# A change to a kernel

A Trainium2 kernel in Tile for eight cores. Each change is traced through the code before it is run; then its result is given, and at the end why.

## The inputs

From the reference program:

~~~python
D_MODEL = 1024
BATCH = 1
SEQ = 128
DEPTH = 2
DEC_BATCH = 1
DEC_SEQ = 1024
PAST_LEN = 128
GRID_W = 64
N_MIXERS = 2
N_HYENA = (DEPTH + 1) // 2
N_ATTN = DEPTH // 2
N_HEADS = 8
HEAD_DIM = D_MODEL // (2 * N_HEADS)
V_DIM = 2 * HEAD_DIM
ROPE_THETA = 10000.0
ROT_FREQS = HEAD_DIM // 4
Q_BLOCK = 128
HYENA_ORDER = 2
SHORT_W = 3
EMB_BANDS = 16
EMB_DIM = 1 + 2 * EMB_BANDS
FILTER_HIDDEN = 64
DECAY_TARGET = 1e-2
DECAY_PCT_SHORT = 0.3
DECAY_PCT_LONG = 1.5
D_FF = 2816
EPS = 1e-6
kernel_name = "hyena_diffattn_prefix_dit_step"
_drawn_inputs = setup_float32
def setup_float32(seed: int = 0) -> dict:
    key = jax.random.key(0)
    ks = iter(jax.random.split(key, 40))
    D = D_MODEL
    def nrm(shape, s):
        return jax.random.normal(next(ks), shape, jnp.float32) * s
    return {
        "x_prompt": nrm((BATCH, SEQ, D), 1.0),
        "x_sample": nrm((DEC_BATCH, DEC_SEQ, D), 1.0),
        "cache_k": nrm((DEC_BATCH, N_ATTN, N_HEADS, PAST_LEN, V_DIM), 1.0),
        "cache_v": nrm((DEC_BATCH, N_ATTN, N_HEADS, PAST_LEN, V_DIM), 1.0),
        "c": nrm((DEC_BATCH, D), 1.0),
        "c_ctx": nrm((D,), 1.0),
        "w_ada": nrm((DEPTH, D, 6 * D), 0.5 * D ** -0.5),
        "b_ada": nrm((DEPTH, 6 * D), 0.01),
        "norm_w": 1.0 + nrm((DEPTH, 4, D), 0.05),
        "hy_w_in": nrm((N_HYENA, D, 3 * D), D ** -0.5),
        "hy_b_in": nrm((N_HYENA, 3 * D), 0.01),
        "hy_w_short": nrm((N_HYENA, SHORT_W, 3 * D), SHORT_W ** -0.5),
        "hy_b_short": nrm((N_HYENA, 3 * D), 0.01),
        "hy_f_w1": nrm((N_HYENA, EMB_DIM, FILTER_HIDDEN), EMB_DIM ** -0.5),
        "hy_f_b1": nrm((N_HYENA, FILTER_HIDDEN), 0.1),
        "hy_f_freq": 1.0 + nrm((N_HYENA, FILTER_HIDDEN), 0.05),
        "hy_f_w2": nrm((N_HYENA, FILTER_HIDDEN, FILTER_HIDDEN), FILTER_HIDDEN ** -0.5),
        "hy_f_b2": nrm((N_HYENA, FILTER_HIDDEN), 0.1),
        "hy_f_w3": nrm((N_HYENA, FILTER_HIDDEN, 2 * D), FILTER_HIDDEN ** -0.5),
        "hy_d_bias": nrm((N_HYENA, D), 0.5),
        "hy_w_out": nrm((N_HYENA, D, D), D ** -0.5),
        "hy_b_out": nrm((N_HYENA, D), 0.01),
        "at_w_qkv": nrm((N_ATTN, D, 3 * D), D ** -0.5),
        "at_w_out": nrm((N_ATTN, D, D), D ** -0.5),
        "at_lambda_q1": nrm((N_ATTN, HEAD_DIM), 0.1),
        "at_lambda_k1": nrm((N_ATTN, HEAD_DIM), 0.1),
        "at_lambda_q2": nrm((N_ATTN, HEAD_DIM), 0.1),
        "at_lambda_k2": nrm((N_ATTN, HEAD_DIM), 0.1),
        "at_subln": 1.0 + nrm((N_ATTN, V_DIM), 0.05),
        "ffn_w_up": nrm((DEPTH, D, 2 * D_FF), D ** -0.5),
        "ffn_w_dw": nrm((DEPTH, 3, 2 * D_FF), 3 ** -0.5),
        "ffn_b_dw": nrm((DEPTH, 2 * D_FF), 0.01),
        "ffn_w_down": nrm((DEPTH, D_FF, D), D_FF ** -0.5),
    }
def setup_float32(seed=0):
    import zlib
    import numpy as np
    out = dict(_drawn_inputs(seed))
    spreads = {}
    factors = {'cache_k': 2.743,
     'hy_b_in': 8.0,
     'hy_b_short': 7.797,
     'hy_f_freq': 3.536,
     'hy_b_out': 62.226,
     'at_lambda_q1': 8.0,
     'at_lambda_k1': 8.0,
     'at_subln': 17.127,
     'ffn_b_dw': 8.0}
    for name, (base, spread) in spreads.items():
        noise = np.random.default_rng([zlib.crc32(name.encode()), seed]).standard_normal(out[name].shape)
        drawn = base * np.exp(spread * noise) if base else spread * noise
        out[name] = __import__('jax').numpy.asarray(drawn.astype(out[name].dtype))
    for name, factor in factors.items():
        out[name] = (out[name] * factor).astype(out[name].dtype)
    return out
def setup_inputs():
    return {k: jnp.asarray(v).astype(jnp.bfloat16) for k, v in setup_float32(0).items()}
~~~

## The kernel

This version passes the check below. Parts that the changes do not touch are left out, as marked.

~~~python
import math
import numpy as np
import ml_dtypes
import concourse.bass as bass
from concourse import mybir
from contextlib import ExitStack
BF = mybir.dt.bfloat16
F32 = mybir.dt.float32
ALU = mybir.AluOpType
AF = mybir.ActivationFunctionType
AX = mybir.AxisListType
G8 = [list(range(8))]
ALL = ("core_a", "core_b", "hbm")
EPS = 1e-6
NCH = 352
JW = (128, 128, 96)
def input_shard_spec():
    return {
        "x_prompt": (None, ALL, None),
# ... lines 20 to 27 stand in the diff
    return np.ascontiguousarray(np.asarray(a, np.float64).astype(np.float32).astype(ml_dtypes.bfloat16))
def _consts():
    c = {}
    def zt(L):
        t = np.linspace(0.0, 1.0, L)[:, None]
        w = 2.0 * math.pi * np.arange(L)[:, None] / L
        bands = np.linspace(1e-4, 15, 16)
        return np.concatenate([t, np.cos(bands * w), -np.sin(bands * w)], axis=-1)
    c["zT"] = np.ascontiguousarray(np.concatenate([zt(1024), zt(128)], 0).T.astype(np.float32))
# ... lines 37 to 39 left out
    dec = lambda L: np.exp(-np.linspace(0.0, 1.0, L)[:, None] * deltas)
    c["decay"] = _bf(np.concatenate([dec(1024), dec(128)], 0))
    t = np.arange(1024)
    ph = (np.outer(t, t) % 2048) * (2 * math.pi / 2048)
    C, S = np.cos(ph), np.sin(ph)
    c["dftc"] = _bf(C)
    c["dfts"] = _bf(S)
# ... lines 47 to 56 left out
    c["dftx"] = _bf(np.concatenate([S0t, M0, Cp, Sp, Sp.T], 1))
    sc = np.zeros((128, 6), np.float32)
    sc[:, 0] = 2.0 / 2048
    sc[:, 1] = 2.0 / 2048
    sc[0, 0] = 1.0 / 2048
    sc[0, 1] = 0.0
    sc[:, 2] = 2.0 / 256
    sc[:, 3] = 2.0 / 256
    sc[0, 2] = 1.0 / 256
    sc[0, 3] = 0.0
    c["sc"] = sc
    r = np.repeat(np.arange(16), 64).astype(np.float64)
# ... lines 69 to 73 left out
    c["rope"] = _bf(np.concatenate([np.tile(cos.T, (2, 1)), np.tile(sin.T, (2, 1))], 1))
    R = np.zeros((128, 128))
    for i in range(128):
        if i % 32 < 16:
            R[i, i + 16] = -1.0
        else:
            R[i, i - 16] = 1.0
    c["misc"] = _bf(np.concatenate([np.eye(128), np.full((128, 128), 1.0 / 1024), np.full((128, 128), 1.0 / 128), R.T, np.ones((128, 128))], 1))
    return c
def kernel(tc, ins, outs):
    nc = tc.nc
    V, S, P, T, SP = nc.vector, nc.scalar, nc.gpsimd, nc.tensor, nc.sync
    lam_init = 0.8 - 0.6 * math.exp(-0.3)
    K = {k: nc.inline_tensor(v, name="cst_" + k) for k, v in _consts().items()}
    pid = nc.partition_id()
    es = ExitStack()
    pp = es.enter_context(tc.sbuf_pool(name="pers", bufs=1))
    big = es.enter_context(tc.psum_pool(name="big", bufs=2))
    sm = es.enter_context(tc.psum_pool(name="sm", bufs=2))
    def bigt():
# ... lines 94 to 168 stand in the diff
    sc_bf = pp.tile([128, 2, 8], BF, name="sc_bf")
    S.activation(sc_bf[:].rearrange("p a b -> p (a b)"), ps[:], AF.Silu)
    ps = smt((128, 8, 128), BF)
    for m in range(8):
        T.transpose(ps[:, m, :], xr[:, m * 128:(m + 1) * 128], ident)
    V.tensor_copy(x32[:, :, 0:128], ps[:])
    ps = smt((128, 8, 16), BF)
    for m in range(8):
        T.transpose(ps[:, m, :], xpr[:, m * 128:(m + 1) * 128], ident[0:16, 0:16])
    V.tensor_copy(x32[:, :, 128:144], ps[:])
    VT = pp.tile([128, 128], F32, name="VT")
    ps = smt((128, 128), BF)
    T.transpose(ps[:], va[:], ident)
    V.tensor_copy(VT[:], ps[:])
    rstd = pp.tile([128, 144], F32, name="rstd")
    sq = pp.tile([128, 8, 144], BF, name="sq")
    def stats(src_sq, eps_out):
        ps = smt((128, 144))
        for m in range(8):
            T.matmul(ps[:], on1024, src_sq[:, m, :], start=(m == 0), stop=(m == 7))
        S.activation(eps_out[:], ps[:], AF.Sqrt, bias=epst[:])
# ... lines 190 to 222 stand in the diff
    def modulate_and_gather(l, hb):
        A, B = AB[:, l, hb, 0], AB[:, l, hb, 1]
        with tc.collective(replica_groups=G8, shared_outs=[hx[0][:], hx[1][:]], sems=2) as cc:
            rs = cc.sems
            for i in range(2):
                mm = slice(4 * i, 4 * i + 4)
                V.tensor_tensor(xn[:, mm], x32[:, mm], rstd[:].unsqueeze(1).to_broadcast([128, 4, 144]), op=ALU.mult)
                for m in range(4 * i, 4 * i + 4):
                    V.tensor_scalar(hb_[:, m, 0:128], xn[:, m, 0:128], A[:, m, 0:1], B[:, m, 0:1], op0=ALU.mult, op1=ALU.add)
                    S.activation(hb_[:, m, 128:144], xn[:, m, 128:144], AF.Identity, bias=B[:, m, 1:2], scale=A[:, m, 1:2])
                cc.remote_dma_broadcast_einops(hx[i][:].rearrange("p r k n -> p r (k n)"), hb_[:, mm].rearrange("p k n -> p (k n)"),
                                               remote_sem=rs[i], repeat="R p f -> S p R f")
            for i in range(2):
# ... lines 236 to 248 stand in the diff
    def yview(y2):
        return [t[:].rearrange("p (b n) -> p b n", b=3)[:, 0:2, 0:288].rearrange("p b (i n) -> p b i n", n=144) for t in y2]
    def yslot(y2, m):
        o = ((m % 4) // 2) * 512 + (m % 2) * 144
        return y2[m // 4][:, o:o + 144]
    def post(l, hb, y2):
        Gt = AB[:, l, hb, 2]
        yv = yview(y2)
        for i in range(2):
            S.activation(ysq[:, 4 * i:4 * i + 4].rearrange("p (b i) n -> p b i n", b=2), yv[i], AF.Square)
        stats(ysq, rstd2)
        for i in range(2):
            for c, (a, b) in enumerate(((0, 128), (128, 144))):
                V.tensor_tensor(yg[:, 4 * i:4 * i + 4, a:b].rearrange("p (b i) n -> p b i n", b=2), yv[i][:, :, :, a:b],
                                Gt[:, 4 * i:4 * i + 4, c].rearrange("p (b i) -> p b i", b=2).unsqueeze(3).to_broadcast([128, 2, 2, b - a]), op=ALU.mult)
        for i in range(2):
            mm = slice(4 * i, 4 * i + 4)
            V.tensor_tensor(yg[:, mm], yg[:, mm], rstd2[:].unsqueeze(1).to_broadcast([128, 4, 144]), op=ALU.mult)
            V.tensor_tensor(x32[:, mm], x32[:, mm], yg[:, mm], op=ALU.add)
            S.activation(sq[:, mm], x32[:, mm], AF.Square)
    modulate_and_gather(0, 0)
    VB = pp.tile([128, 3, 16], F32, name="VB")
    for j in range(3):
        ps = smt((128, 16), BF)
        T.transpose(ps[0:JW[j], :], vb[:, j * 128:j * 128 + JW[j]], ident[0:16, 0:16])
        V.tensor_copy(VB[0:JW[j], j, :], ps[0:JW[j], :])
    VD = pp.tile([64, 8], F32, name="VD")
    ps = smt((128, 8), BF)
    T.transpose(ps[0:64, 0:7], vd[0:7, :], ident[0:7, 0:7])
    V.tensor_copy(VD[:, 0:7], ps[0:64, 0:7])
# ... lines 279 to 290 stand in the diff
            ps = smt()
            T.matmul(ps[0:64, 0:b - a], wl, rhs[:, a:b], start=True, stop=True)
            S.activation(argt[:, a:b], ps[0:64, 0:b - a], AF.Identity, bias=fb[:, bcol:bcol + 1], scale=VD[:, 1:2])
        V.tensor_scalar(redt[:], argt[:], 1.0 / (2 * math.pi), MAGIC, op0=ALU.mult, op1=ALU.add)
        V.tensor_scalar(redt[:], redt[:], MAGIC, -2 * math.pi, op0=ALU.subtract, op1=ALU.mult)
        V.tensor_tensor(redt[:], redt[:], argt[:], op=ALU.add)
        V.tensor_scalar(redt[:], redt[:], 3.14159, -3.14159, op0=ALU.min, op1=ALU.max)
# ... lines 298 to 314 stand in the diff
        for i in range(n):
            t = t0 + i
            T.matmul(ps[:, i * 256:(i + 1) * 256], hidf[:, t * 128:(t + 1) * 128], w3c[:, 0, :], start=True, stop=False)
            T.matmul(ps[:, i * 256:(i + 1) * 256], hidb[:, t * 128:(t + 1) * 128], w3c[:, 1, :], start=False, stop=True)
        V.tensor_tensor(hpm[:, t0:t0 + n], ps[:, 0:n * 256].rearrange("p (t a n) -> p t a n", t=n, a=2),
                        dec[:, t0:t0 + n].unsqueeze(2).to_broadcast([128, n, 2, 128]), op=ALU.mult)
    S0v = dX[:, 0:1024].rearrange("p (t n) -> p t n", t=8)
    M0v = dX[:, 1024:2048]
    Cp, Spf, Mp = dX[:, 2048:2176], dX[:, 2176:2304], dX[:, 2304:2432]
    kA = hyp.tile([128, 9, 128], BF, name="kA")
    kB = hyp.tile([128, 9, 128], BF, name="kB")
    kA2 = hyp.tile([128, 2, 128], BF, name="kA2")
    def dft(src, use_s0):
        for which in range(2):
            for g in range(2):
                ps = smt()
                for i in range(4):
                    kc = g * 4 + i
                    for t in range(8):
                        if which == 0:
                            w = dC[:, t, kc * 128:(kc + 1) * 128]
                        elif kc == 0 and use_s0:
                            w = S0v[:, t, :]
                        else:
                            w = dS[:, t, kc * 128:(kc + 1) * 128]
                        T.matmul(ps[:, i * 128:(i + 1) * 128], w, src(t, which), start=(t == 0), stop=(t == 7))
                yield which, g, ps
    for which, g, ps in dft(lambda t, w: hpm[:, t, w, :], False):
        dst = (kA, kB)[which]
        if g == 0:
            S.activation(dst[:, 0, :], ps[:, 0:128], AF.Copy, scale=scv[:, which:which + 1])
            S.activation(dst[:, 1:4, :], ps[:, 128:512].rearrange("p (a n) -> p a n", n=128), AF.Copy, scale=2.0 / 2048)
        else:
            S.activation(dst[:, 4:8, :], ps[:].rearrange("p (a n) -> p a n", n=128), AF.Copy, scale=2.0 / 2048)
    ps = smt()
    T.matmul(ps[:, 0:128], Cp, hpm[:, 8, 0, :], start=True, stop=True)
    T.matmul(ps[:, 128:256], Spf, hpm[:, 8, 1, :], start=True, stop=True)
    S.activation(kA[:, 8, :], ps[:, 0:128], AF.Copy, scale=scv[:, 2:3])
    S.activation(kB[:, 8, :], ps[:, 128:256], AF.Copy, scale=scv[:, 3:4])
    V.tensor_copy(kA2[:, 0, :], kA[:, 0, :])
    V.tensor_copy(kA2[:, 1, :], kA[:, 8, :])
    ps = smt()
    for t in range(8):
        T.matmul(ps[0:1, 0:128], S0v[:, t, 0:1], hpm[:, t, 0, :], start=(t == 0), stop=(t == 7))
# ... lines 359 to 366 stand in the diff
        hmm(ps, lambda k: w_in[:, k, s * 128:(s + 1) * 128], list(range(8)), True, True)
        xb = hyp.tile([128, 1154], BF, name="xb", tag="xb", bufs=2)
        S.activation(xb[:, 0:128], ps[:, 382:510], AF.Identity, bias=VT[:, 65 + s:66 + s])
# ... lines 370 to 376 stand in the diff
        V.tensor_copy(u[:, 1153:1154], uf[:, 1153:1154])
        U.append(u)
# ... lines 379 to 385 stand in the diff
    V.tensor_copy(un[:, 0:4], ps[:, 0:4])
    V.tensor_copy(un[:, 4:8], ps[:, 4:8])
# ... lines 388 to 395 stand in the diff
    T.matmul(ps[:, 0:128], Cp, un[:, 8, :], start=True, stop=True)
    T.matmul(ps[:, 128:256], Spf, un[:, 8, :], start=True, stop=True)
    S.activation(ur[:, 8, :], ps[:, 0:128], AF.Copy)
# ... lines 399 to 406 stand in the diff
    V.tensor_tensor(t3[:], ur[:], kB[:], op=ALU.mult)
    V.tensor_tensor(qq[:, 1:8], us[:, 1:8], kA[:, 1:8], op=ALU.mult)
    V.tensor_tensor(qq[:, 0], us[:, 0], kA2[:, 0], op=ALU.mult)
    V.tensor_tensor(qq[:, 8], us[:, 8], kA2[:, 1], op=ALU.mult)
    V.tensor_tensor(qq[:], qq[:], t3[:], op=ALU.add)
    a2i = [pp.tile([128, 8, 144], BF, name=f"a2i{j}") for j in range(3)]
    a2o = [pp.tile([128, 8, 144], BF, name=f"a2o{j}") for j in range(3)]
    V.memset(a2i[2][96:128], 0.0)
    def a2a(cc, sem, j):
        cc.remote_dma_broadcast_einops(a2o[j][:], a2i[j][:], remote_sem=sem, rearrange="R p S f -> S p R f")
    with tc.collective(replica_groups=G8, shared_outs=[a2o[0][:]], sems=1) as cc:
        ps = bigt()
        for q in range(2):
            o = ps[:, 512 + q * 512:1024 + q * 512]
            for k in range(8):
                T.matmul(o, re[:, k, :], dC[:, k, q * 512:(q + 1) * 512], start=(k == 0), stop=False)
            for k in range(8):
                m = M0v[:, q * 512:(q + 1) * 512] if k == 0 else dS[:, k, q * 512:(q + 1) * 512]
                T.matmul(o, qq[:, k, :], m, start=False, stop=(k == 7))
        T.matmul(ps[:, 382:510], re[:, 8, :], Cp, start=True, stop=False)
        T.matmul(ps[:, 382:510], qq[:, 8, :], Mp, start=False, stop=True)
        yt = hyp.tile([128, 1154], BF, name="yt", tag="xb", bufs=2)
        V.scalar_tensor_tensor(yt[:, 0:128], uu[:, 0:128], VT[:, 64:65], ps[:, 382:510], op0=ALU.mult, op1=ALU.add)
        V.scalar_tensor_tensor(yt[:, 130:1154], uu[:, 130:1154], VT[:, 64:65], ps[:, 512:1536], op0=ALU.mult, op1=ALU.add)
        V.tensor_tensor(a2i[0][:, :, 128:144], yt[:, 0:128].rearrange("p (r n) -> p r n", n=16), u0[:, 0:128].rearrange("p (r n) -> p r n", n=16), op=ALU.mult)
        V.tensor_tensor(a2i[0][:, :, 0:128], yt[:, 130:1154].rearrange("p (r n) -> p r n", n=128), u0[:, 130:1154].rearrange("p (r n) -> p r n", n=128), op=ALU.mult)
# ... lines 433 to 446 stand in the diff
            for k in range(8):
                T.matmul(yslot(y2, m), w[:, k, m * 128:(m + 1) * 128], a2o[0][:, k, :], start=(k == 0), stop=(k == 7 and bias is None))
            if bias is not None:
                T.matmul(yslot(y2, m), bias[:, m * 128:(m + 1) * 128], ones[0:1, 0:72].unsqueeze(1).to_broadcast([1, 2, 72]), start=False, stop=True)
# ... lines 451 to 471 stand in the diff
                M = JW[j]
                pg, pv = bigt(), bigt()
                V.memset(pg[:, 510:512], 0.0)
                V.memset(pv[:, 510:512], 0.0)
# ... lines 476 to 482 stand in the diff
                else:
                    hmm(pg, lg, list(range(8)), True, True)
                    hmm(pv, lv, list(range(8)), True, True)
# ... lines 486 to 499 stand in the diff
                a2a(cc, cc.sems[j], j)
# ... lines 501 to 515 stand in the diff
    on32 = atp.tile([64, 128], F32, name="on32")
    V.memset(on32[:], 1.0)
    ps = smt((128, 2))
    T.matmul(ps[:], on32[:], lamt[:], start=True, stop=True)
    lame = atp.tile([128, 3], F32, name="lame")
    S.activation(lame[:, 0:2], ps[:], AF.Exp)
    V.tensor_tensor(lame[:, 2:3], lame[:, 1:2], lame[:, 0:1], op=ALU.subtract)
    V.tensor_scalar(lame[:, 2:3], lame[:, 2:3], -lam_init, None, op0=ALU.add)
    subw = atp.tile([128, 1], F32, name="subw")
    V.tensor_scalar(subw[:], VT[:, 80:81], 1.0 - lam_init, None, op0=ALU.mult)
    kT = atp.tile([128, 1280], BF, name="kT")
    qT = atp.tile([128, 1152], BF, name="qT")
    ps = smt((128, 128), BF)
    T.transpose(ps[:], ckr[:], ident)
# ... lines 530 to 536 stand in the diff
        t1 = atp.tile([128, 1024], BF, name="rt1", tag="rt1")
        V.tensor_tensor(t1[:], raw[:], rope[:, 0, :], op=ALU.mult)
        for q in range(2):
            p2 = smt()
            T.matmul(p2[:], RT, raw[:, q * 512:(q + 1) * 512], start=True, stop=True)
            t2_ = atp.tile([128, 512], BF, name="rt2", tag="rt2", bufs=2)
            V.tensor_tensor(t2_[:], p2[:], rope[:, 1, q * 512:(q + 1) * 512], op=ALU.mult)
            V.tensor_tensor(dst[:, o + q * 512:o + (q + 1) * 512], t1[:, q * 512:(q + 1) * 512], t2_[:], op=ALU.add)
    kvn = atp.tile([128, 256], BF, name="kvn")
    for g in range(2):
        ps = smt()
        for i in range(4):
            r = g * 4 + i
            for k in range(8):
                T.matmul(ps[:, i * 128:(i + 1) * 128], hx[k // 4][:, r, k % 4, 0:128], wq[:, k, 256:384], start=(k == 0), stop=(k == 7))
        S.activation(Vn[:, 1 + g * 4:5 + g * 4, :], ps[:].rearrange("p (a n) -> p a n", n=128), AF.Copy)
    ps = smt()
    for k in range(8):
        T.matmul(ps[:, 0:128].rearrange("p (r n) -> p r n", n=16), wq[:, k, 256:384], hx[k // 4][:, :, k % 4, 128:144], start=(k == 0), stop=(k == 7))
    vxT = atp.tile([128, 128], BF, name="vxT")
    S.activation(vxT[:], ps[:, 0:128], AF.Copy)
    ps = smt((128, 128), BF)
    T.transpose(ps[:], vxT[:], ident)
    V.tensor_copy(kvn[:, 128:256], ps[:])
    V.tensor_copy(Vn[:, 9, :], kvn[:, 128:256])
    ps = smt((128, 128), BF)
    T.transpose(ps[:], kT[:, 1152:1280], ident)
    V.tensor_copy(kvn[:, 0:128], ps[:])
    kva = atp.tile([128, 8, 256], BF, name="kva", tag="rope")
    with tc.collective(replica_groups=G8, shared_outs=[kva[:]], sems=1) as cc:
        cc.remote_dma_broadcast_einops(kva[:], kvn[:], remote_sem=cc.sems[0], repeat="R p f -> S p R f")
        cc.wait_inc(cc.sems[0], 16, acquire=[kva[:]])
    SP.dma_start(outs[2][0, 0].rearrange("h p d -> p h d"), kva[:, :, 0:128])
    SP.dma_start(outs[3][0, 0].rearrange("h p d -> p h d"), kva[:, :, 128:256])
    def softmax_parts(qcols, kcols, nk):
        Pt, D = [], []
        for s in range(2):
# ... lines 574 to 577 left out
            st = atp.tile([128, 4], F32, name="st", tag="st", bufs=4)
            V.reduce_max(st[:, 0:1], ps[:, 0:nk], axis=AX.X)
            V.tensor_scalar(st[:, 1:2], st[:, 0:1], -0.125, None, op0=ALU.mult)
            p = atp.tile([128, 1152], BF, name="pt", tag="pt", bufs=4)
            S.activation(p[:, 0:nk], ps[:, 0:nk], AF.Exp, bias=st[:, 1:2], scale=0.125, accum_out=st[:, 2:3])
            V.reciprocal(st[:, 3:4], st[:, 2:3])
            d = atp.tile([128, 128], BF, name="dg", tag="dg", bufs=4)
            if s == 0:
                V.tensor_scalar(d[:], ident, st[:, 3:4], None, op0=ALU.mult)
            else:
                V.tensor_scalar(d[:], ident, st[:, 3:4], lame[:, 2:3], op0=ALU.mult, op1=ALU.mult)
            Pt.append(p)
            D.append(d)
        return Pt, D
    def combine(Pt, D, PT, qo, nb):
        for g in range(0, nb, 4):
            n = min(4, nb - g)
            ps = smt()
# ... lines 596 to 599 left out
            src = ps[:, 0:n * 128].rearrange("p (a n) -> p a n", n=128)
            if g == 0:
                V.tensor_copy(PT[:, g:g + n, qo:qo + 128], src)
            else:
                S.activation(PT[:, g:g + n, qo:qo + 128], src, AF.Copy)
# ... lines 605 to 614 left out
    with tc.collective(replica_groups=G8, shared_outs=[a2o[0][:]], sems=1) as cc:
# ... lines 616 to 627 left out
        ps = smt()
        T.matmul(ps[:, 0:128], Vn[:, 9, :], PT[:, 0, 0:128], start=True, stop=True)
        subln(ps[:, 0:128], 128, a2i[0][:, :, 128:144])
        a2a(cc, cc.sems[0], 0)
        cc.wait_inc(cc.sems[0], 16, acquire=[a2o[0][:]])
# ... lines 633 to 639 left out
    ps = smt((128, 8, 128), BF)
# ... lines 641 to 643 left out
    ps = smt((16, 8, 128), BF)
# ... lines 645 to 649 left out
    with tc.collective(replica_groups=G8, shared_outs=[hx[0][:], hx[1][:], xpa[0][:], xpa[1][:]], sems=4) as cc:
        for i in range(2):
            cs = slice(512 * i, 512 * i + 512)
            cc.remote_dma_broadcast_einops(xa[i], xo[:, cs], remote_sem=cc.sems[2 * i], repeat="R p f -> S p R f")
            cc.remote_dma_broadcast_einops(xpa[i][:], xpo[:, cs], remote_sem=cc.sems[2 * i + 1], repeat="R p f -> S p R f")
        for i in range(2):
            cc.wait_inc(cc.sems[2 * i], 16, acquire=[hx[i][:]])
            cc.wait_inc(cc.sems[2 * i + 1], 16, acquire=[xpa[i][:]])
# ... lines 658 to 662 left out
~~~

## The check

Each version is built for the chip and then run in the instruction-level simulator with its race detector on. The run must end, and the outputs must be finite and agree with the reference within bounds. A version can fail by a data race, a semaphore race, a deadlock, NaN or inf, wrong values, a read of memory that it has not written, or a refusal by the build. The simulator fills memory that was never written with NaN and refuses most reads of bytes that still belong to an earlier tile. Tile gives a tile its slot at its first write; tiles of one tag take their slots in the order in which the code first writes them, while other ready work may be reordered; a deadlock over slots is found when the kernel is built.

## Change 1, to the kernel above

~~~diff
--- before.py
+++ after.py
@@ -20,8 +20,6 @@
         "x_sample": (None, ALL, None),
         "cache_k": (None, None, ALL, None, None),
         "cache_v": (None, None, ALL, None, None),
-        "w_ada": (None, None, ALL),
-        "b_ada": (None, ALL),
         "hy_d_bias": (None, ALL),
     }
 def _bf(a):
@@ -94,75 +92,90 @@
         return big.tile([128, 1536], F32, name="bigp", tag="bigp")
     def smt(shape=(128, 512), dt=F32):
         return sm.tile(list(shape), dt, name="smp", tag="smp")
-    misc = pp.tile([128, 640], BF, name="misc")
-    SP.dma_start(misc[:], K["misc"][:, :])
-    ident, on1024, on128, RT, ones = (misc[:, i * 128:(i + 1) * 128] for i in range(5))
+    def dep(d, on):
+        tc.add_manual_dep(d.ins, on.ins.name, mybir.DependencyInfo(mybir.DependencyClass.Sync, mybir.DependencyReason.DATA), reason="load window")
+        return d
+    ep_ = tc.sbuf_pool(name="early", bufs=1, side="right")
+    ep = ep_.__enter__()
     hy = tc.sbuf_pool(name="hy", bufs=1)
     hyp = hy.__enter__()
+    vc = pp.tile([16, 128], BF, name="vc")
+    misc = pp.tile([128, 640], BF, name="misc")
+    ident, on1024, on128, RT, ones = (misc[:, i * 128:(i + 1) * 128] for i in range(5))
     epst = pp.tile([128, 1], F32, name="epst")
     V.memset(epst[:], EPS)
-    xr = hyp.tile([128, 1024], BF, name="xr")
-    xpr = hyp.tile([16, 1024], BF, name="xpr")
-    vc = pp.tile([16, 128], BF, name="vc")
+    va = pp.tile([128, 128], BF, name="va")
+    V.memset(va[:], 0.0)
+    wadaA = ep.tile([128, 8, 256], BF, name="wadaA")
+    xr = ep.tile([128, 1024], BF, name="xr")
+    xpr = ep.tile([16, 1024], BF, name="xpr")
+    wada = lambda l: ins["w_ada"][l].rearrange("(k p) n -> p k n", p=128)
     S.dma_start(vc[0:8, :], ins["c"].rearrange("o (k p) -> (o k) p", p=128))
     S.dma_start(vc[8:16, :], ins["c_ctx"].rearrange("(k p) -> k p", p=128))
+    SP.dma_start(misc[:], K["misc"][:, :])
+    SP.dma_start(wadaA[:], wada(0)[:, :, bass.ds(pid * 256, 256)])
     SP.dma_start(xr[:], ins["x_sample"][0])
     S.dma_start(xpr[:], ins["x_prompt"][0])
-    va = pp.tile([128, 128], BF, name="va")
-    V.memset(va[:], 0.0)
+    P.dma_start(va[81:83, :], ins["b_ada"][0].rearrange("(j p) -> j p", p=128)[bass.ds(pid * 2, 2), :])
     P.dma_start(va[0:64, :], ins["norm_w"].rearrange("l j (m p) -> (l j m) p", p=128))
-    P.dma_start(va[81:93, :], ins["b_ada"].rearrange("l (j p) -> (l j) p", p=128))
-    wada = hyp.tile([128, 8, 768], BF, name="wada0")
-    SP.dma_start(wada[:], ins["w_ada"][0].rearrange("(k p) n -> p k n", p=128))
-    vd = pp.tile([8, 64], BF, name="vd")
-    P.dma_start(vd[0:1, :], ins["hy_f_b1"][:, :])
-    P.dma_start(vd[1:2, :], ins["hy_f_freq"][:, :])
-    P.dma_start(vd[2:3, :], ins["hy_f_b2"][:, :])
-    for i, n in enumerate(["at_lambda_q1", "at_lambda_q2", "at_lambda_k1", "at_lambda_k2"]):
-        P.dma_start(vd[3 + i:4 + i, :], ins[n][:, :])
-    V.memset(vd[7:8, :], 0.0) if False else None
-    fw = hyp.tile([64, 128], BF, name="fw")
-    P.dma_start(fw[0:33, 0:64], ins["hy_f_w1"][0])
-    P.dma_start(fw[0:64, 64:128], ins["hy_f_w2"][0])
-    w3 = hyp.tile([64, 2, 128], BF, name="w3")
-    P.dma_start(w3[:], ins["hy_f_w3"][0].rearrange("j (s q) -> j s q", s=2)[:, :, bass.ds(pid * 128, 128)])
-    zT = hyp.tile([33, 1152], F32, name="zT")
-    S.dma_start(zT[:], K["zT"][:, :])
-    P.dma_start(va[64:65, :], ins["hy_d_bias"][:, :])
+    P.dma_start(va[83:87, :], ins["b_ada"][0].rearrange("(j p) -> j p", p=128)[bass.ds(pid * 4 + 16, 4), :])
+    P.dma_start(va[87:93, :], ins["b_ada"][1].rearrange("(j p) -> j p", p=128)[bass.ds(pid * 6, 6), :])
     P.dma_start(va[65:68, :], ins["hy_b_in"][0].rearrange("(s q) -> s q", s=3)[:, bass.ds(pid * 128, 128)])
     P.dma_start(va[68:77, :], ins["hy_w_short"][0].rearrange("t (s q) -> (t s) q", s=3)[:, bass.ds(pid * 128, 128)])
     P.dma_start(va[77:80, :], ins["hy_b_short"][0].rearrange("(s q) -> s q", s=3)[:, bass.ds(pid * 128, 128)])
-    P.dma_start(va[80:81, :], ins["at_subln"][:, :])
+    S.dma_start(va[64:65, :], ins["hy_d_bias"][:, :])
+    S.dma_start(va[80:81, :], ins["at_subln"][:, :])
+    fw = ep.tile([64, 128], BF, name="fw")
+    S.dma_start(fw[0:33, 0:64], ins["hy_f_w1"][0])
+    S.dma_start(fw[0:64, 64:128], ins["hy_f_w2"][0])
+    vd = pp.tile([8, 64], BF, name="vd")
+    S.dma_start(vd[0:1, :], ins["hy_f_b1"][:, :])
+    S.dma_start(vd[1:2, :], ins["hy_f_freq"][:, :])
+    S.dma_start(vd[2:3, :], ins["hy_f_b2"][:, :])
+    zT = ep.tile([33, 1152], F32, name="zT", tag="zT")
+    SP.dma_start(zT[:], K["zT"][:, :])
+    w3 = ep.tile([64, 2, 128], BF, name="w3")
+    P.dma_start(w3[:], ins["hy_f_w3"][0].rearrange("j (s q) -> j s q", s=2)[:, :, bass.ds(pid * 128, 128)])
+    scv = pp.tile([128, 6], F32, name="scv")
+    P.dma_start(scv[:], K["sc"][:, :])
+    dec = ep.tile([128, 9, 128], BF, name="dec")
+    SP.dma_start(dec[:], K["decay"].rearrange("(t p) n -> p t n", p=128)[:, :, bass.ds(pid * 128, 128)])
+    dC = hyp.tile([128, 8, 1024], BF, name="dC")
+    dS = hyp.tile([128, 8, 1024], BF, name="dS")
+    dX = hyp.tile([128, 2432], BF, name="dX")
+    def load4(t, src):
+        for q in range(4):
+            SP.dma_start(t[:, 2 * q:2 * q + 2], src.rearrange("(k p) n -> p k n", p=128)[:, 2 * q:2 * q + 2])
+    load4(dC, K["dftc"])
+    load4(dS, K["dfts"])
+    SP.dma_start(dX[:], K["dftx"][:, :])
+    w_in = hyp.tile([128, 8, 384], BF, name="w_in")
+    for s in (2, 1, 0):
+        SP.dma_start(w_in[:, :, s * 128:(s + 1) * 128], ins["hy_w_in"][0].rearrange("(k p) n -> p k n", p=128)[:, :, bass.ds(pid * 128 + s * 1024, 128)])
+    wadaB = ep.tile([128, 8, 512], BF, name="wadaB")
+    wadaC = pp.tile([128, 8, 1024], BF, name="wadaC", tag="wo")[:, :, 0:768]
+    for q in range(2):
+        SP.dma_start(wadaB[:, 4 * q:4 * q + 4], wada(0)[:, 4 * q:4 * q + 4, bass.ds(pid * 512 + 2048, 512)])
+    for q in range(2):
+        SP.dma_start(wadaC[:, 4 * q:4 * q + 4], wada(1)[:, 4 * q:4 * q + 4, bass.ds(pid * 768, 768)])
     bout = pp.tile([1, 1024], BF, name="bout")
     P.dma_start(bout[:], ins["hy_b_out"][:, :])
-    scv = pp.tile([128, 6], F32, name="scv")
-    S.dma_start(scv[:], K["sc"][:, :])
+    for i, n in enumerate(["at_lambda_q1", "at_lambda_q2", "at_lambda_k1", "at_lambda_k2"]):
+        P.dma_start(vd[3 + i:4 + i, :], ins[n][:, :])
     vb = pp.tile([16, 352], BF, name="vb")
     for l in range(2):
         P.dma_start(vb[l * 8:l * 8 + 6, :], ins["ffn_w_dw"][l].rearrange("t (h q) -> (t h) q", h=2)[:, bass.ds(pid * NCH, NCH)])
         P.dma_start(vb[l * 8 + 6:l * 8 + 8, :], ins["ffn_b_dw"][l].rearrange("(h q) -> h q", h=2)[:, bass.ds(pid * NCH, NCH)])
-    w_in = hyp.tile([128, 8, 384], BF, name="w_in")
-    for s in range(3):
-        SP.dma_start(w_in[:, :, s * 128:(s + 1) * 128], ins["hy_w_in"][0].rearrange("(k p) n -> p k n", p=128)[:, :, bass.ds(pid * 128 + s * 1024, 128)])
-    dec = hyp.tile([128, 9, 128], BF, name="dec")
-    SP.dma_start(dec[:], K["decay"].rearrange("(t p) n -> p t n", p=128)[:, :, bass.ds(pid * 128, 128)])
-    dC = hyp.tile([128, 8, 1024], BF, name="dC")
-    dS = hyp.tile([128, 8, 1024], BF, name="dS")
-    dX = hyp.tile([128, 2432], BF, name="dX")
-    SP.dma_start(dC[:], K["dftc"].rearrange("(k p) n -> p k n", p=128))
-    SP.dma_start(dX[:], K["dftx"][:, :])
-    SP.dma_start(dS[:], K["dfts"].rearrange("(k p) n -> p k n", p=128))
-    wada1 = hyp.tile([128, 8, 768], BF, name="wada1", tag="wada0")
-    SP.dma_start(wada1[:], ins["w_ada"][1].rearrange("(k p) n -> p k n", p=128))
     wo = [None, None]
-    wo[0] = pp.tile([128, 8, 1024], BF, name="wo", tag="wo")
-    SP.dma_start(wo[0][:], ins["hy_w_out"][0].rearrange("(k p) n -> p k n", p=128))
     def load_up(l):
         t = pp.tile([128, 8, 704], BF, name="wup", tag="wup")
+        ds = []
         for s in range(2):
-            SP.dma_start(t[:, :, s * NCH:(s + 1) * NCH], ins["ffn_w_up"][l].rearrange("(k p) n -> p k n", p=128)[:, :, bass.ds(pid * NCH + s * 2816, NCH)])
-        return t
-    wup = [load_up(0), None]
+            for q in range(2):
+                ds.append(SP.dma_start(t[:, 4 * q:4 * q + 4, s * NCH:(s + 1) * NCH], ins["ffn_w_up"][l].rearrange("(k p) n -> p k n", p=128)[:, 4 * q:4 * q + 4, bass.ds(pid * NCH + s * 2816, NCH)]))
+        return t, ds
+    wup = [load_up(0)[0], None]
+    wo[0] = pp.tile([128, 8, 1024], BF, name="wo", tag="wo")
     x32 = pp.tile([128, 8, 144], F32, name="x32")
     ps = smt((128, 16), BF)
     T.transpose(ps[:], vc[:], ident[0:16, 0:16])
@@ -190,33 +203,36 @@
         V.reciprocal(eps_out[:], eps_out[:])
     S.activation(sq[:], x32[:], AF.Square)
     stats(sq, rstd)
-    mymod = pp.tile([128, 2, 12], F32, name="mymod")
-    mods = pp.tile([128, 2, 8, 12], F32, name="mods")
-    def ada(l, w):
-        ps = smt((128, 12))
-        for j in range(6):
-            for k in range(8):
-                T.matmul(ps[:, 2 * j:2 * j + 2], w[:, k, j * 128:(j + 1) * 128], sc_bf[:, :, k], start=(k == 0), stop=(k == 7))
-        V.tensor_tensor(mymod[:, l, :].rearrange("p (j s) -> p j s", s=2), ps[:].rearrange("p (j s) -> p j s", s=2),
-                        VT[:, 81 + 6 * l:87 + 6 * l].unsqueeze(2).to_broadcast([128, 6, 2]), op=ALU.add)
-        with tc.collective(replica_groups=G8, shared_outs=[mods[:, l]], sems=1) as cc:
+    mymod = pp.tile([128, 24], F32, name="mymod")
+    modA = pp.tile([128, 8, 4], F32, name="modA")
+    modB = pp.tile([128, 8, 20], F32, name="modB")
+    def ada(parts, dst):
+        n0 = parts[0][3]
+        for w, nc_, row, col in parts:
+            ps = smt((128, 2 * nc_))
+            for j in range(nc_):
+                for k in range(8):
+                    T.matmul(ps[:, 2 * j:2 * j + 2], w[:, k, j * 128:(j + 1) * 128], sc_bf[:, :, k], start=(k == 0), stop=(k == 7))
+            V.tensor_tensor(mymod[:, col:col + 2 * nc_].rearrange("p (j s) -> p j s", s=2), ps[:].rearrange("p (j s) -> p j s", s=2),
+                            VT[:, row:row + nc_].unsqueeze(2).to_broadcast([128, nc_, 2]), op=ALU.add)
+        n = dst.shape[-1]
+        with tc.collective(replica_groups=G8, shared_outs=[dst[:]], sems=1) as cc:
             (r,) = cc.sems
-            cc.remote_dma_broadcast_einops(mods[:, l], mymod[:, l, :], remote_sem=r, repeat="R p f -> S p R f")
-            cc.wait_inc(r, 16, acquire=[mods[:, l]])
-    ada(0, wada)
+            cc.remote_dma_broadcast_einops(dst[:], mymod[:, n0:n0 + n], remote_sem=r, repeat="R p f -> S p R f")
+            cc.wait_inc(r, 16, acquire=[dst[:]])
+    ada([(wadaA, 2, 81, 0)], modA)
     AB = pp.tile([128, 2, 2, 3, 8, 2], F32, name="AB")
-    def prep(l):
-        md = mods[:, l].rearrange("p r (j s) -> p (r j) s", s=2)
-        for hb in range(2):
-            sh = md[:, hb * 24:hb * 24 + 8, :]
-            scl = md[:, hb * 24 + 8:hb * 24 + 16, :]
-            gt = md[:, hb * 24 + 16:hb * 24 + 24, :]
-            w0 = VT[:, (l * 4 + hb * 2) * 8:(l * 4 + hb * 2) * 8 + 8].unsqueeze(2).to_broadcast([128, 8, 2])
-            w1 = VT[:, (l * 4 + hb * 2 + 1) * 8:(l * 4 + hb * 2 + 1) * 8 + 8].unsqueeze(2).to_broadcast([128, 8, 2])
-            V.scalar_tensor_tensor(AB[:, l, hb, 0], scl, 1.0, w0, op0=ALU.add, op1=ALU.mult)
-            V.tensor_copy(AB[:, l, hb, 1], sh)
-            V.tensor_tensor(AB[:, l, hb, 2], gt, w1, op=ALU.mult)
-    prep(0)
+    modt = pp.tile([128, 2, 48, 2], F32, name="modt")
+    def prep(l, hb, which):
+        md = modt[:, l, hb * 24:hb * 24 + 24, :]
+        nw = lambda j: VT[:, (l * 4 + hb * 2 + j) * 8:(l * 4 + hb * 2 + j) * 8 + 8].unsqueeze(2).to_broadcast([128, 8, 2])
+        if which == 0:
+            V.scalar_tensor_tensor(AB[:, l, hb, 0], md[:, 8:16], 1.0, nw(0), op0=ALU.add, op1=ALU.mult)
+            V.tensor_copy(AB[:, l, hb, 1], md[:, 0:8])
+        else:
+            V.tensor_tensor(AB[:, l, hb, 2], md[:, 16:24], nw(1), op=ALU.mult)
+    V.tensor_copy(modt[:, 0, 0:16].rearrange("p (r j) s -> p r (j s)", r=8), modA[:])
+    prep(0, 0, 0)
     hb_ = pp.tile([128, 8, 144], BF, name="hb_")
     xn = pp.tile([128, 8, 144], F32, name="xn")
     hx = [pp.tile([128, 8, 4, 144], BF, name=f"hx{i}") for i in range(2)]
@@ -236,13 +252,16 @@
                 cc.wait_inc(rs[i], 16, acquire=[hx[i][:]])
     def hmm(ps, lhs, ks, start, stop):
         M = lhs(0).shape[-1]
+        first = None
         for k in ks:
             h = hx[k // 4]
             st, sp_ = start and k == ks[0], stop and k == ks[-1]
             w = lhs(k)
             for q in range(2):
-                T.matmul(ps[0:M, 512 + q * 512:1024 + q * 512].rearrange("p (r n) -> p r n", n=128), w, h[:, 4 * q:4 * q + 4, k % 4, 0:128], start=st, stop=sp_)
+                mm_ = T.matmul(ps[0:M, 512 + q * 512:1024 + q * 512].rearrange("p (r n) -> p r n", n=128), w, h[:, 4 * q:4 * q + 4, k % 4, 0:128], start=st, stop=sp_)
+                first = first or mm_
             T.matmul(ps[0:M, 382:510].rearrange("p (r n) -> p r n", n=16), w, h[:, :, k % 4, 128:144], start=st, stop=sp_)
+        return first
     ysq = pp.tile([128, 8, 144], BF, name="ysq")
     yg = xn
     rstd2 = pp.tile([128, 144], F32, name="rstd2")
@@ -279,12 +298,12 @@
     fb = pp.tile([64, 2], F32, name="fb")
     V.tensor_tensor(fb[:, 0:1], VD[:, 0:1], VD[:, 1:2], op=ALU.mult)
     V.tensor_tensor(fb[:, 1:2], VD[:, 2:3], VD[:, 1:2], op=ALU.mult)
-    fw32 = hyp.tile([64, 128], F32, name="fw32")
+    fw32 = ep.tile([64, 128], F32, name="fw32")
     V.tensor_copy(fw32[0:33, 0:64], fw[0:33, 0:64])
     V.tensor_copy(fw32[:, 64:128], fw[:, 64:128])
-    argt = hyp.tile([64, 1152], F32, name="argt")
-    redt = hyp.tile([64, 1152], F32, name="redt")
-    hid = hyp.tile([64, 1152], F32, name="hid", tag="zT")
+    argt = ep.tile([64, 1152], F32, name="argt", tag="argt")
+    redt = ep.tile([64, 1152], F32, name="redt")
+    hid = ep.tile([64, 1152], F32, name="hid", tag="zT")
     MAGIC = 12582912.0
     def filt_layer(wl, rhs, bcol):
         for (a, b) in ((0, 512), (512, 1024), (1024, 1152)):
@@ -298,17 +317,17 @@
     filt_layer(fw32[0:33, 0:64], zT, 0)
     S.activation(hid[:], redt[:], AF.Sin)
     filt_layer(fw32[:, 64:128], hid, 1)
-    hidf = hyp.tile([64, 1152], BF, name="hidf")
-    hidb = hyp.tile([64, 1152], BF, name="hidb")
+    hidf = ep.tile([64, 1152], BF, name="hidf", tag="argt")
+    hidb = ep.tile([64, 1152], BF, name="hidb", tag="zT")
     S.activation(hidf[:], redt[:], AF.Sin)
     V.tensor_copy(hidb[:], hidf[:])
     V.memset(hidb[:, 0:1], 0.0)
     V.memset(hidb[:, 1024:1025], 0.0)
-    w3c = hyp.tile([64, 2, 256], BF, name="w3c")
+    w3c = ep.tile([64, 2, 256], BF, name="w3c")
     V.tensor_copy(w3c[:, :, 0:128], w3[:])
     V.tensor_copy(w3c[:, 0, 128:256], w3[:, 0, :])
     V.tensor_scalar(w3c[:, 1, 128:256], w3[:, 1, :], -1.0, None, op0=ALU.mult)
-    hpm = hyp.tile([128, 9, 2, 128], BF, name="hpm")
+    hpm = ep.tile([128, 9, 2, 128], BF, name="hpm")
     for t0 in range(0, 9, 2):
         n = min(2, 9 - t0)
         ps = smt()
@@ -359,8 +378,25 @@
     T.matmul(ps[0:1, 128:256], Spf[:, 0:1], hpm[:, 8, 0, :], start=True, stop=True)
     S.activation(kA2[0:1, 0, :], ps[0:1, 0:128], AF.Copy, scale=1.0 / 2048)
     S.activation(kA2[0:1, 1, :], ps[0:1, 128:256], AF.Copy, scale=1.0 / 256)
-    ada(1, wada1)
-    prep(1)
+    ada([(wadaB, 4, 83, 4), (wadaC, 6, 87, 12)], modB)
+    V.tensor_copy(modt[:, 0, 16:48].rearrange("p (r j) s -> p r (j s)", r=8), modB[:, :, 0:8])
+    V.tensor_copy(modt[:, 1].rearrange("p (r j) s -> p r (j s)", r=8), modB[:, :, 8:20])
+    prep(0, 0, 1)
+    for l_, h_ in ((0, 1), (1, 0), (1, 1)):
+        prep(l_, h_, 0)
+        prep(l_, h_, 1)
+    ep_.__exit__(None, None, None)
+    dnp = es.enter_context(tc.sbuf_pool(name="dn", bufs=1, side="right", reuse_waits="tile"))
+    def load_down(l):
+        t = dnp.tile([128, 8, 3, 1024], BF, name="wdn", tag="wdn")
+        v = ins["ffn_w_down"][l].rearrange("(s c) n -> c s n", s=8)
+        ds = []
+        for j in range(3):
+            for q in range(4):
+                ds.append(SP.dma_start(t[0:JW[j], 2 * q:2 * q + 2, j, :], v[j * 128:j * 128 + JW[j], 2 * q:2 * q + 2, :]))
+        return t, ds
+    load4(wo[0], ins["hy_w_out"][0])
+    wdn = [load_down(0)[0], None]
     U = []
     for s in (2, 1, 0):
         ps = bigt()
@@ -370,7 +406,7 @@
         S.activation(xb[:, 130:1154], ps[:, 512:1536], AF.Identity, bias=VT[:, 65 + s:66 + s])
         V.memset(xb[:, 128:130], 0.0)
         u = hyp.tile([128, 1154], BF, name="u", tag=f"u{s}")
-        uf = hyp.tile([128, 1154], F32, name="uf", tag="argt")
+        uf = hyp.tile([128, 1154], F32, name="uf")
         V.tensor_scalar(uf[:], xb[:], VT[:, 71 + s:72 + s], VT[:, 77 + s:78 + s], op0=ALU.mult, op1=ALU.add)
         V.scalar_tensor_tensor(uf[:, 1:1154], xb[:, 0:1153], VT[:, 68 + s:69 + s], uf[:, 1:1154], op0=ALU.mult, op1=ALU.add)
         V.scalar_tensor_tensor(u[:, 0:1153], xb[:, 1:1154], VT[:, 74 + s:75 + s], uf[:, 0:1153], op0=ALU.mult, op1=ALU.add)
@@ -379,7 +415,7 @@
     uv, u1, u0 = U
     uu = hyp.tile([128, 1154], BF, name="uu")
     V.tensor_tensor(uu[:], uv[:], u1[:], op=ALU.mult)
-    un = hyp.tile([128, 9, 128], BF, name="un")
+    un = hyp.tile([128, 9, 128], BF, name="un", tag="un")
     ps = smt((128, 8, 128), BF)
     for t in range(8):
         T.transpose(ps[:, t, :], uu[:, 130 + t * 128:258 + t * 128], ident)
@@ -388,8 +424,8 @@
     ps = smt((128, 128), BF)
     T.transpose(ps[:], uu[:, 0:128], ident)
     V.tensor_copy(un[:, 8, :], ps[:])
-    ur = hyp.tile([128, 9, 128], BF, name="ur")
-    us = hyp.tile([128, 9, 128], BF, name="us")
+    ur = hyp.tile([128, 9, 128], BF, name="ur", tag="u2")
+    us = hyp.tile([128, 9, 128], BF, name="us", tag="u1")
     for which, g, ps in dft(lambda t, w: un[:, t, :], True):
         S.activation((ur, us)[which][:, 4 * g:4 * g + 4, :], ps[:].rearrange("p (a n) -> p a n", n=128), AF.Copy)
     ps = smt()
@@ -399,8 +435,8 @@
     S.activation(us[:, 8, :], ps[:, 128:256], AF.Copy)
     re = hyp.tile([128, 9, 128], BF, name="re")
     qq = hyp.tile([128, 9, 128], BF, name="qq")
-    t2 = hyp.tile([128, 9, 128], BF, name="t2", tag="hidf")
-    t3 = hyp.tile([128, 9, 128], BF, name="t3", tag="hidb")
+    t2 = hyp.tile([128, 9, 128], BF, name="t2", tag="un")
+    t3 = hyp.tile([128, 9, 128], BF, name="t3")
     V.tensor_tensor(re[:], ur[:], kA[:], op=ALU.mult)
     V.tensor_tensor(t2[:], us[:], kB[:], op=ALU.mult)
     V.tensor_tensor(re[:], re[:], t2[:], op=ALU.subtract)
@@ -433,14 +469,7 @@
         a2a(cc, cc.sems[0], 0)
         cc.wait_inc(cc.sems[0], 16, acquire=[a2o[0][:]])
     hy.__exit__(None, None, None)
-    dnp = es.enter_context(tc.sbuf_pool(name="dn", bufs=1, reuse_waits="tile"))
-    def load_down(l):
-        t = dnp.tile([128, 8, 3, 1024], BF, name="wdn", tag="wdn")
-        v = ins["ffn_w_down"][l].rearrange("(s c) n -> c s n", s=8)
-        for j in range(3):
-            for q in range(2):
-                SP.dma_start(t[0:JW[j], 4 * q:4 * q + 4, j, :], v[j * 128:j * 128 + JW[j], 4 * q:4 * q + 4, :])
-        return t
+    ffp = es.enter_context(tc.sbuf_pool(name="ff", bufs=1, reuse_waits="tile"))
     def out_proj(w, bias):
         y2 = [bigt(), bigt()]
         for m in range(8):
@@ -451,21 +480,31 @@
         return y2
     post(0, 0, out_proj(wo[0], bout))
     stats(sq, rstd)
-    wdn = [load_down(0), None]
     modulate_and_gather(0, 1)
-    wo[1] = pp.tile([128, 8, 1024], BF, name="wo", tag="wo")
-    SP.dma_start(wo[1][:], ins["at_w_out"][0].rearrange("(k p) n -> p k n", p=128))
     atp = es.enter_context(tc.sbuf_pool(name="at", bufs=1, reuse_waits="tile"))
     wq = atp.tile([128, 8, 384], BF, name="wq")
-    for s in range(3):
-        SP.dma_start(wq[:, :, s * 128:(s + 1) * 128], ins["at_w_qkv"][0].rearrange("(k p) n -> p k n", p=128)[:, :, bass.ds(pid * 128 + s * 1024, 128)])
     rope = atp.tile([128, 2, 1024], BF, name="rope")
-    SP.dma_start(rope[:], K["rope"].rearrange("p (a n) -> p a n", a=2))
     ckr = atp.tile([128, 128], BF, name="ckr")
-    SP.dma_start(ckr[:], ins["cache_k"][0, 0, 0])
     Vn = atp.tile([128, 10, 128], BF, name="Vn")
-    SP.dma_start(Vn[:, 0, :], ins["cache_v"][0, 0, 0])
-    def ffn(l):
+    def loads_attention(on):
+        wo[1] = pp.tile([128, 8, 1024], BF, name="wo", tag="wo")
+        ds = []
+        for s in range(3):
+            ds.append(SP.dma_start(wq[:, :, s * 128:(s + 1) * 128], ins["at_w_qkv"][0].rearrange("(k p) n -> p k n", p=128)[:, :, bass.ds(pid * 128 + s * 1024, 128)]))
+        ds.append(SP.dma_start(rope[:], K["rope"].rearrange("p (a n) -> p a n", a=2)))
+        ds.append(SP.dma_start(ckr[:], ins["cache_k"][0, 0, 0]))
+        ds.append(SP.dma_start(Vn[:, 0, :], ins["cache_v"][0, 0, 0]))
+        for q in range(4):
+            ds.append(SP.dma_start(wo[1][:, 2 * q:2 * q + 2], ins["at_w_out"][0].rearrange("(k p) n -> p k n", p=128)[:, 2 * q:2 * q + 2]))
+        for d in ds:
+            dep(d, on)
+    def loads_ffn1(on):
+        for i, f in enumerate((load_up, load_down)):
+            t, ds = f(1)
+            (wup, wdn)[i][1] = t
+            for d in ds:
+                dep(d, on)
+    def ffn(l, on_start=None):
         w = wup[l]
         with tc.collective(replica_groups=G8, shared_outs=[t[:] for t in a2o], sems=3) as cc:
             for j in range(3):
@@ -476,7 +515,9 @@
                 lg = lambda k: w[:, k, j * 128:j * 128 + M]
                 lv = lambda k: w[:, k, NCH + j * 128:NCH + j * 128 + M]
                 if j == 0:
-                    hmm(pg, lg, [0, 1, 2, 3], True, False)
+                    first = hmm(pg, lg, [0, 1, 2, 3], True, False)
+                    if on_start:
+                        on_start(first)
                     hmm(pv, lv, [0, 1, 2, 3], True, False)
                     hmm(pg, lg, [4, 5, 6, 7], False, True)
                     hmm(pv, lv, [4, 5, 6, 7], False, True)
@@ -486,14 +527,14 @@
                 cv = []
                 for hf, ps in ((0, pg), (1, pv)):
                     c = lambda tap: VB[0:M, j, l * 8 + tap * 2 + hf:l * 8 + tap * 2 + hf + 1]
-                    a = dnp.tile([128, 1154], F32, name="cva", tag=f"cva{hf}")
+                    a = ffp.tile([128, 1154], F32, name="cva", tag=f"cva{hf}")
                     S.activation(a[0:M], ps[0:M, 382:1536], AF.Identity, bias=c(3), scale=c(1))
                     V.scalar_tensor_tensor(a[0:M, 1:1154], ps[0:M, 382:1535], c(0), a[0:M, 1:1154], op0=ALU.mult, op1=ALU.add)
-                    b = dnp.tile([128, 1154], BF, name="cvb", tag=f"cvb{hf}")
+                    b = ffp.tile([128, 1154], BF, name="cvb", tag=f"cvb{hf}")
                     V.scalar_tensor_tensor(b[0:M, 0:1153], ps[0:M, 383:1536], c(2), a[0:M, 0:1153], op0=ALU.mult, op1=ALU.add)
                     V.tensor_copy(b[0:M, 1153:1154], a[0:M, 1153:1154])
                     cv.append(b)
-                sg = dnp.tile([128, 1154], BF, name="sg", tag="sg")
+                sg = ffp.tile([128, 1154], BF, name="sg", tag="sg")
                 S.activation(sg[0:M], cv[0][0:M], AF.Silu)
                 V.tensor_tensor(a2i[j][0:M, :, 128:144], sg[0:M, 0:128].rearrange("p (r n) -> p r n", n=16), cv[1][0:M, 0:128].rearrange("p (r n) -> p r n", n=16), op=ALU.mult)
                 V.tensor_tensor(a2i[j][0:M, :, 0:128], sg[0:M, 130:1154].rearrange("p (r n) -> p r n", n=128), cv[1][0:M, 130:1154].rearrange("p (r n) -> p r n", n=128), op=ALU.mult)
@@ -501,15 +542,14 @@
             for j in range(3):
                 cc.wait_inc(cc.sems[j], 16, acquire=[a2o[j][:]])
         y2 = [bigt(), bigt()]
-        for m in range(8):
-            for j in range(3):
-                for s in range(8):
-                    T.matmul(yslot(y2, m), wdn[l][0:JW[j], s, j, m * 128:(m + 1) * 128], a2o[j][0:JW[j], s, :], start=(j == 0 and s == 0), stop=(j == 2 and s == 7))
+        for j in range(3):
+            for s in range(8):
+                for m in range(8):
+                    T.matmul(yslot(y2, m), wdn[l][0:JW[j], s, j, m * 128:(m + 1) * 128], a2o[j][0:JW[j], s, :], start=(j == 0 and s == 0 and m % 2 == 0), stop=(j == 2 and s == 7), skip_group_check=True)
         return y2
-    post(0, 1, ffn(0))
+    y2 = ffn(0, loads_attention)
+    post(0, 1, y2)
     stats(sq, rstd)
-    wup[1] = load_up(1)
-    wdn[1] = load_down(1)
     modulate_and_gather(1, 0)
     lamt = atp.tile([64, 2], F32, name="lamt")
     V.tensor_tensor(lamt[:], VD[:, 3:5], VD[:, 5:7], op=ALU.mult)
@@ -530,7 +570,9 @@
     V.tensor_copy(kT[:, 0:128], ps[:])
     for which, dst, o, op_ in ((1, kT, 128, 1152), (0, qT, 0, 1024)):
         ps = bigt()
-        hmm(ps, lambda k: wq[:, k, which * 128:(which + 1) * 128], list(range(8)), True, True)
+        first = hmm(ps, lambda k: wq[:, k, which * 128:(which + 1) * 128], list(range(8)), True, True)
+        if which == 1:
+            loads_ffn1(first)
         raw = atp.tile([128, 1024], BF, name="raw", tag="raw", bufs=2)
         S.activation(raw[:], ps[:, 512:1536], AF.Copy)
         S.activation(dst[:, op_:op_ + 128], ps[:, 382:510], AF.Copy)
~~~

### Trace

1. Hunks in order.
- The shard spec drops `w_ada` and `b_ada`.
- The load block is rewritten: right-side pool `early`; tiles `wadaA`, `wadaB`, `wadaC` (tag `wo`); loads split; `dep` helper added.
- Modulation: `mods` becomes `modA`, `modB`, `modt`; `ada` takes parts; `prep` takes `which`.
- `hmm` returns its first matmul.
- Filter tiles move to `ep` with tags `argt` and `zT`.
- The second `ada`, `ep_.__exit__`, pool `dn` on the right, and the `wo[0]` and `wdn` loads come before the Hyena projections.
- `ur`, `us`, `t2` take tags `u2`, `u1`, `un`; `uf` and `t3` get their own.
- Pool `ff` holds the FFN scratch; `loads_attention` and `loads_ffn1` hang on matmuls.
- The down projection loops j, s, m with new start flags.

2. Modulation indices. Is every chunk taken by exactly one core? Part A reads columns `pid * 256`, chunks 2·pid and 2·pid+1: 0, 1 on core 0, 6, 7 on core 3, 14, 15 on core 7. Part B reads `pid * 512 + 2048`, chunk 16+4·pid: 16..19, 28..31, 44..47. Part C reads `pid * 768`, six chunks of layer 1, up to 47. Bias rows use the same bases (`pid * 2`, `pid * 4 + 16`, `pid * 6`) into va 81:83, 83:87, 87:93, and `ada` adds VT rows 81, 83, 87. They match.

3. Gather shapes. `mymod` columns are 0:4, 4:12, 12:24. For `modA`, n0=0 and n=4; for `modB`, n0=4 and n=20, so 4:24, all written first. `modt[:, 0, 0:16]` with r=8 is [128,8,4], equal to `modA`. `modt[:, 0, 16:48]` is [128,8,8] against `modB[:, :, 0:8]`; `modt[:, 1]` is [128,8,12] against `8:20`. `prep(0, 0, 0)` reads chunks 0:16 only, already copied. The gate, chunks 16:24, is read by `prep(0, 0, 1)` after its copy and before `post(0, 0, ...)`. No unwritten read appears.

4. PSUM in `ada`: part B uses 8 columns in one `smt` bank. Each column pair finishes its eight k before the next start, so a start clears bits only of finished sums, whose data remain.

5. First reads in the load block. `va` is memset whole, then rows 0:93 are filled: 0:64, 64, 65:80, 80, 81:93. `vd` rows 0:3 come from the ACT queue and 3:7 from Pool; the transpose reads `vd[0:7, :]`. All three `w_in` slices and all four quarters of `dC` and `dS` are loaded. The moved loads keep their tile names, and Tile generates the waits.

6. Tag `wo`, one slot. First writes come as `wadaC`, then `wo[0]` (`load4` after the second `ada`), then `wo[1]` inside `ffn(0)`. The early `tile()` call for `wo[0]` takes no slot. `wadaC`'s last reader is in `ada([... (wadaC, 6, 87, 12)], modB)`, before `load4(wo[0], ...)`. `wo[0]`'s last reader is `out_proj(wo[0], bout)`, before `ffn(0, loads_attention)`. Could SP stall on something queued behind itself? The loads that `ada` needs, `wadaB` and `wadaC`, precede `load4(wo[0])` in the code. No cycle.

7. Filter tags. `zT`: zT is read by the first `filt_layer`, hid is written after it and read by the second, then `hidb` is written. `argt`: its last read is the second layer's `redt[:] + argt[:]`, ahead of the activation writing `hidf`. The filter matmuls read `hidf` and `hidb`, with no later occupant. Each old occupant is dead before its successor's first write.

8. Hyena tags. `U` is built for s = 2, 1, 0, so `uv` has tag u2 and `u1` tag u1. Both are last read by `V.tensor_tensor(uu[:], uv[:], u1[:], ...)`; `ur` and `us` are first written in the later `dft`. `u0`, needed for `a2i[0]`, keeps its slot. `un` is last read by the `Spf, un[:, 8, :]` matmul; `t2` comes after the copies to `ur` and `us`. `t3` has its own slot, so `re` and `qq` do not collide.

9. Pool `early` closes while `hy` is open. They sit on opposite sides, so neither is above the other. Does an `ep` tile live on? `hpm` is last read for `kA2`, `wadaB` in the second `ada`, `dec` in the `hpm` products: all before `ep_.__exit__`. The `dn` loads over those bytes carry `reuse_waits="tile"`.

10. Space while `hy` and `dn` coexist, padded to 32 bytes per partition.
Persistent: vc through scv 1856, vd 128, wo 16384, bout 2048, vb 704, wup 11264, x32 4608, sc_bf 32, VT 512, rstd 576, sq 2304, mymod 96, modA 128, modB 640, AB and modt 1536, hb_ 2304, xn 4608, hx 18432, ysq 2304, rstd2 576, VB, VD, fb 256, a2i and a2o 13824. Total 85120.
hy: dC and dS 32768, dX 4864, w_in 6144, kA, kB, kA2 5120, xb 2×2336, three u 7008, uf 4640, uu 2336, un, re, qq, t3 9216. Total 76768.
dn: 8·3·1024·2 = 49152.
The sum is 211040. The Trainium skill's SBUF page gives 224−16, about 208 KiB, so about 1,800 bytes remain. With `early` (4096+2048+2048+256+4608+512+2304+8192+512+4608+4608+1024+4608 = 39424) in place of dn, the sum is lower. It fits, narrowly.

11. Down projection. `yslot` puts m=0 at columns 0:144 and m=1 at 144:288 of one bank; m=2, 3 lie at 512 and 656, the next bank; m=4..7 repeat in `y2[1]`. At j=0, s=0, m=0 starts and clears the bank's bits; m=1 without start finds its columns clear and overwrites; m=2 starts the second bank, m=3 overwrites. At s=1 no matmul starts and all add. At j=2, s=7 each m gets stop. Do interleaved groups destroy each other? The Trainium skill's PSUM page allows start on only the first matmul in a bank and quadrant, with disjoint columns, which is this pattern. All outputs cover 128 partitions; K=96 for j=2 changes only the contraction, and `wdn` and `a2o` are read as `0:JW[j]`, rows that were written.

12. Could m=1 be issued ahead of m=0 at s=0? Both write the same bank of the one tile `y2[0]`, where Tile gives two TensorE instructions queue order; the skill's tensor engine page keeps matmuls in issue order. `skip_group_check=True` covers the simulator's complaint about open groups. A small residue of doubt stays with the scheduler.

13. Held loads. `dep(d, on)` makes each attention load wait for the first `pg` matmul of `ffn(0)`, which needs only `wup[0]`, `hx` and a free `big` slot, none of them from those loads. `loads_ffn1` hangs on the first K-projection matmul, which needs `wq`, loaded earlier. `wup[1]` and `wdn[1]` need the slots of layer 0, whose last readers are earlier matmuls. `wup[1]` and `wdn[1]` are assigned before `ffn(1)`; `wo[1]` is set in `ffn(0)`. The 96-row `wdn` load matches its readers.

14. The FFN scratch in `ffp` is opened after `hy.__exit__`; the cva, cvb and sg lines change only their pool. `uf` at bufs=1 over three trips is reused after its last read by the copy of column 1153.

15. Weighing: nothing traced leads to a failure. The riskiest new access is the m=1 write without start, closed by `m % 2 == 0` on the first matmul of each bank over disjoint columns. Next come the roughly 1,800 bytes of slack and the manual edges. The forecast is a pass.

Verdict before the run: it passes the check (chance of passing: 83 in 100).

### Result

The version passed the check.

## Why change 1 passed

A near version was refused by the build:

~~~text
ValueError: Not enough space for pool "dn" with 48 kb per partition, max_allocated=0 in MemoryType.SB. There was 43 kb per partition left
Pool allocated at kernel.py:389
~~~

From that version to this one:

~~~diff
--- before.py
+++ after.py
@@ -416,5 +416,5 @@
     uu = hyp.tile([128, 1154], BF, name="uu")
     V.tensor_tensor(uu[:], uv[:], u1[:], op=ALU.mult)
-    un = hyp.tile([128, 9, 128], BF, name="un")
+    un = hyp.tile([128, 9, 128], BF, name="un", tag="un")
     ps = smt((128, 8, 128), BF)
     for t in range(8):
@@ -425,6 +425,6 @@
     T.transpose(ps[:], uu[:, 0:128], ident)
     V.tensor_copy(un[:, 8, :], ps[:])
-    ur = hyp.tile([128, 9, 128], BF, name="ur")
-    us = hyp.tile([128, 9, 128], BF, name="us")
+    ur = hyp.tile([128, 9, 128], BF, name="ur", tag="u2")
+    us = hyp.tile([128, 9, 128], BF, name="us", tag="u1")
     for which, g, ps in dft(lambda t, w: un[:, t, :], True):
         S.activation((ur, us)[which][:, 4 * g:4 * g + 4, :], ps[:].rearrange("p (a n) -> p a n", n=128), AF.Copy)
@@ -436,5 +436,5 @@
     re = hyp.tile([128, 9, 128], BF, name="re")
     qq = hyp.tile([128, 9, 128], BF, name="qq")
-    t2 = hyp.tile([128, 9, 128], BF, name="t2")
+    t2 = hyp.tile([128, 9, 128], BF, name="t2", tag="un")
     t3 = hyp.tile([128, 9, 128], BF, name="t3")
     V.tensor_tensor(re[:], ur[:], kA[:], op=ALU.mult)
~~~

The tightest place is SBUF space. The new right-side pool `dn` opens while `hy` is still open, and its one tile `t = dnp.tile([128, 8, 3, 1024], BF, name="wdn", tag="wdn")` takes 8·3·1024·2 = 49152 bytes, 48 KiB per partition. The near version was refused with 43 kb left for that pool.

It differs only in three hunks: `un` and `t2` had separate slots, and `ur` and `us` did not use tags `u2` and `u1`. Each such tile is 9·128·2 = 2304 bytes. `ur` and `us` now fit in the 2336-byte slots of `u`, and `t2` in the slot of `un`, so three slots, 6912 bytes (6.75 KiB), go away. 43 plus 6.75 exceeds 48.

The sharing is sound because each old tile is dead first: `V.tensor_tensor(uu[:], uv[:], u1[:], op=ALU.mult)` is the last read of `uv` and `u1`, and `un` is last read by the forward transforms before `t2`. `u0`, read later, keeps tag `u0`.

The interleaved down projection holds through `start=(j == 0 and s == 0 and m % 2 == 0)`: one bit-clearing start per bank, disjoint columns, which the PSUM page of the Trainium skill allows.

On a chip. No chip run of this version is shown, and a pass in the simulator leaves that open.

The trace in hindsight. Steps 8 and 10 decided it: the shared tags are sound and the space fits. The sum in step 10 agrees with the message: about 1,800 bytes left here, minus 6912 in the near version, leaves `dn` about 5,100 short of its 49152, so about 44,000 bytes, about 43 KiB.

The counts of step 10 hold on a recount: "un, re, qq, t3 9216" is right, and "AB and modt 1536" is 2·2·3·8·2·4 = 768 plus 2·48·2·4 = 768. 

The pass settles the doubts over slack, the manual edges and, for the simulator, the matmul order in step 12. Step 12's remark on `skip_group_check=True` rested on a guess.

To carry over. When a pool is moved to open while a large one is still open, add up the padded bytes of both in full, and for each tag shared to make room check that the old tile's last read precedes the new tile's first write.
